# A change to a kernel

A Trainium2 kernel in Tile. Each change is traced through the code before it is run; then its result is given, and at the end why.

## The inputs

From the reference program:

~~~python
D_MODEL = 1024
BATCH = 1
SEQ = 256
DEPTH = 2
N_MIXERS = 2
N_NSA_LAYERS = (DEPTH + 1) // 2
N_DIFF_LAYERS = DEPTH // 2
HEAD_DIM = 64
ROPE_DIM = HEAD_DIM // 4
ROPE_THETA = 500000.0
NSA_HEADS = D_MODEL // HEAD_DIM
NSA_GROUPS = 4
NSA_HPG = NSA_HEADS // NSA_GROUPS
CMP_BLOCK = 32
CMP_STRIDE = 16
CMP_HIDDEN = 2 * HEAD_DIM
SEL_BLOCK = 64
SEL_TOPK = 16
WINDOW = 512
NSA_Q_CHUNK = 64
NSA_Q_W = NSA_HEADS * HEAD_DIM
NSA_KV_W = NSA_GROUPS * HEAD_DIM
NSA_IN = NSA_Q_W + 6 * NSA_KV_W + 3 * NSA_HEADS
DIFF_HEADS = D_MODEL // (2 * HEAD_DIM)
DIFF_V_DIM = 2 * HEAD_DIM
DIFF_W = DIFF_HEADS * 2 * HEAD_DIM
DIFF_IN = 3 * DIFF_W
ATT_BLOCK = 128
D_FF = 4 * D_MODEL
EPS = 1e-6
NEG_INF = -1e30
SEL_FORCE = 1e6
kernel_name = "hybrid_nsa_diffattn_adaln_trunk"
~~~

The reference program's inputs, by name, type and shape:

~~~text
x: float32 [1, 256, 1024]
c: float32 [1, 1024]
positions: int32 [1, 256]
ln_mix_g: float32 [2, 1024]
ln_mlp_g: float32 [2, 1024]
w_ada: float32 [2, 1024, 6144]
b_ada: float32 [2, 6144]
w_mlp_in: float32 [2, 1024, 4096]
w_mlp_out: float32 [2, 4096, 1024]
nsa_w_in: float32 [1, 1024, 2608]
nsa_b_gate: float32 [1, 48]
nsa_q_gain: float32 [1, 64]
nsa_k_gain: float32 [1, 3, 64]
nsa_pe_k: float32 [1, 32, 64]
nsa_w_ck1: float32 [1, 2048, 128]
nsa_w_ck2: float32 [1, 128, 64]
nsa_pe_v: float32 [1, 32, 64]
nsa_w_cv1: float32 [1, 2048, 128]
nsa_w_cv2: float32 [1, 128, 64]
nsa_w_out: float32 [1, 1024, 1024]
diff_w_in: float32 [1, 1024, 3072]
diff_q_gain: float32 [1, 64]
diff_k_gain: float32 [1, 64]
diff_lq1: float32 [1, 64]
diff_lk1: float32 [1, 64]
diff_lq2: float32 [1, 64]
diff_lk2: float32 [1, 64]
diff_subln_g: float32 [1, 128]
diff_w_out: float32 [1, 1024, 1024]
~~~

## The kernel

This version passes the check below. Parts that the changes do not touch are left out, as marked.

~~~python
import math
from contextlib import ExitStack
import concourse.bass as bass
import concourse.tile as tile
from concourse import mybir
from concourse._compat import with_exitstack
F32 = mybir.dt.float32
F32R = mybir.dt.float32r
I32 = mybir.dt.int32
AF = mybir.ActivationFunctionType
ALU = mybir.AluOpType
AX = mybir.AxisListType
PSUM = bass.MemoryType.PSUM
P = 128
D = 1024
KT = D // P
S = 256
DFF = 4096
EPS = 1e-6
NEG = -1e30
LAM_INIT = 0.8 - 0.6 * math.exp(-0.3 * 1)
RND = 12582912.0
INV2PI = 0.15915494309189535
PI2 = (6.28125, 0.0019350051879882812, 3.0199157663446334e-07)
HALF_PI = 1.5707963267948966
@with_exitstack
def body(ctx: ExitStack, tc: tile.TileContext, a):
    nc = tc.nc
    vec, act, pool, pe = nc.vector, nc.scalar, nc.gpsimd, nc.tensor
    cp = ctx.enter_context(tc.tile_pool(name="cp", bufs=1))
    wp = ctx.enter_context(tc.tile_pool(name="wp", bufs=1))
    tp = ctx.enter_context(tc.tile_pool(name="tp", bufs=1))
    ap_ = ctx.enter_context(tc.tile_pool(name="ap", bufs=1))
    sp = ctx.enter_context(tc.tile_pool(name="sp", bufs=1))
    pp = ctx.enter_context(tc.tile_pool(name="pp", bufs=1, space=PSUM))
    def bank(tag="tr"):
        return pp.tile([P, 512], F32, name=tag, tag=tag, bufs={"acc": 4, "sc": 2, "tr": 2}[tag])
    def tmp():
        return tp.tile([P, 512], F32, name="t", tag="t", bufs=8)
    def w4(name, dt=F32):
        return wp.tile([P, 1024], dt, name=name, tag="w", bufs=31)
    def q4():
        return w4("q4").rearrange("p (i s) -> p i s", i=4)
    def z4():
        return w4("z4", F32R).rearrange("p (i s) -> p i s", i=4)
    def small(shape, name, bufs=3, dt=F32):
        return sp.tile(shape, dt, name=name, tag=name, bufs=bufs)
    def split(h, l, src):
        act.copy(h, src)
        vec.tensor_tensor(l, src, h.bitcast(F32), op=ALU.subtract)
    def mm3(out, x, w, start, stop):
        pe.matmul(out, x[0], w[0], start=start, stop=False, skip_group_check=True)
        pe.matmul(out, x[0], w[1], start=False, stop=False, skip_group_check=True)
        pe.matmul(out, x[1], w[0], start=False, stop=stop, skip_group_check=True)
    look, ahead_dma = [3], [16]
    items, units = [], []
    pos = {"dma": 0, "unit": 0}
    def k2(r):
        return r.rearrange("p (k n) -> p k n", k=2)
    def k4(r):
        return r.rearrange("p (k n) -> p k n", k=4)
    def whole(r):
        return r
    def plan(*srcs, n=1024):
        items.append(srcs)
        units.append(("w", len(items) - 1, n))
        return len(units) - 1
    def plan_ada(l, c0, fin):
        st = {}
        for k in range(KT):
            items.append([(whole, a["w_ada"][l, k * P : (k + 1) * P, c0 : c0 + 1024])])
            units.append(("a", len(items) - 1, st, k, fin))
    def plan_ada_pe(src, fin):
        for j in range(4):
            items.append(src(j))
        units.append(("p", len(items) - 4, fin))
    def plan_first(j):
        def src(i):
            w = a["w_ada"][0, 256 * i : 256 * i + 256].rearrange("(k p) n -> p k n", p=P)
            return [((lambda r, e=e: k2(r)[:, :, 256 * e : 256 * e + 256]), w[:, :, c0 : c0 + 256])
                    for e, c0 in enumerate((256 * j, D + 256 * j))]
        def fin(acc):
            cs = ada_cols_pe(acc)
            set_shift(0, 0, 2 * j, cs[:, 0:2])
            set_scale(0, 0, 2 * j, cs[:, 2:4])
        plan_ada_pe(src, fin)
    done = {}
    raws = {}
    def issue(n):
        while pos["dma"] < min(len(items), n):
            i = pos["dma"]
            pos["dma"] += 1
            raws[i] = w4("wr")
            for f, src in items[i]:
                nc.sync.dma_start(f(raws[i]), src)
# ... lines 96 to 133 left out
    def done_to(u, hold=None):
        while pos["unit"] <= u:
            do_unit(hold)
    def use(u):
        ahead = 0
        for v in range(u, len(units)):
            if units[v][0] == "w":
                ahead += 1
                if ahead > look[0] - 1:
                    break
            done_to(v)
        h, l = done.pop(u)
        return lambda c, w: (h[:, c : c + w], l[:, c : c + w])
    def weave(side, fill):
        for n in side:
            for _ in range(n or 0):
                next(fill, None)
        for _ in fill:
            pass
    def chain(*gens):
        for g in gens:
            yield from g
    ident = cp.tile([P, P], F32, name="ident")
    consts = cp.tile([P, 384 + 8 + 34 + 8], F32, name="consts")
# ... lines 158 to 162 left out
    NR = 44
# ... lines 164 to 167 left out
    xt = cp.tile([P, 2, D], F32, name="xt")
# ... lines 169 to 182 left out
    nhalf = cp.tile([P, 1], F32, name="nhalf")
    vec.memset(nhalf, -0.5)
    onesP = cp.tile([P, P], F32, name="onesP")
    vec.memset(onesP, 1.0)
    vec.memset(rows, 0.0)
    condz = cp.tile([P, 8, 32], F32, name="condz")
# ... lines 189 to 191 left out
    def rsqrt_mean(ss, w, shape, name):
        m, r, t = (small(shape, name + c) for c in "mrt")
        vec.tensor_scalar(m, ss, 1.0 / w, EPS, op0=ALU.mult, op1=ALU.add)
        act.activation(t, m, AF.Ln)
        act.activation(r, t, AF.Exp, scale=-0.5)
        vec.tensor_tensor(t, r, r, op=ALU.mult)
        vec.tensor_tensor(t, t, m, op=ALU.mult)
        vec.tensor_scalar(t, t, -0.5, 1.5, op0=ALU.mult, op1=ALU.add)
        vec.tensor_tensor(r, r, t, op=ALU.mult)
        return r
# ... lines 202 to 205 left out
    cex = small([P, 8], "cex", 1)
    act.activation(cex, ccol, AF.Exp, scale=-1.0)
    vec.tensor_scalar(cex, cex, 1.0, None, op0=ALU.add)
    vec.reciprocal(cex, cex)
    cond = cp.tile([P, 8], F32, name="cond")
    vec.tensor_tensor(cond, ccol, cex, op=ALU.mult)
    vec.tensor_copy(condz[:, :, 0], cond)
    modA, modB = {}, {}
    for l in range(2):
        for m in range(2):
            modA[l, m] = cp.tile([P, 8], F32, name=f"mA{l}{m}")
            modB[l, m] = cp.tile([P, 8], F32, name=f"mB{l}{m}")
    gates_row = {}
    def ada_cols_pe(acc):
        bk = bank()
        for b in range(4):
            pe.transpose(bk[:, b * P : (b + 1) * P], acc[:, b * P : (b + 1) * P], ident)
        cs = small([P, 8], "acs", 2)[:, 0:4]
        vec.reduce_sum(cs, bk.rearrange("p (b r s) -> p b r s", b=4, s=32)[:, :, :, 0], axis=AX.X)
        return cs
    def ada_cols(acc):
        bk = bank()
        for c in range(4):
            pe.matmul(bk[32 * c : 32 * c + 32, 0:256], onesP[:, 0:32], acc[:, 256 * c : 256 * c + 256], start=True,
                      stop=True, skip_group_check=True, tile_position=(0, 32 * c))
        row = tmp()[:, 0:256]
        act.copy(row, bk[:, 0:256])
        bk = bank()
# ... lines 234 to 239 left out
    def set_shift(l, m, k0, cs):
        n = cs.shape[1]
        b0 = 48 * l + 24 * m + k0
        vec.tensor_tensor(modB[l, m][:, k0 : k0 + n], cs, bcol[:, b0 : b0 + n], op=ALU.add)
    def set_scale(l, m, k0, cs):
        n = cs.shape[1]
        b0 = 48 * l + 24 * m + 8 + k0
        c0 = 96 + 16 * m + 8 * l + k0
        A = modA[l, m][:, k0 : k0 + n]
        vec.tensor_tensor(A, cs, bcol[:, b0 : b0 + n], op=ALU.add)
        vec.scalar_tensor_tensor(A, A, 1.0, bcol[:, c0 : c0 + n], op0=ALU.add, op1=ALU.mult)
    def fin_shift(l, m):
        return lambda acc: set_shift(l, m, 0, ada_cols(acc))
    def fin_scale(l, m):
        return lambda acc: set_scale(l, m, 0, ada_cols(acc))
    def gate_bias(l, m):
        g = cp.tile([P, D], F32, name="g", tag="g", bufs=1)
        c0 = (2 + 3 * m) * D
        nc.gpsimd.dma_start(g, a["b_ada"][l : l + 1, c0 : c0 + D].to_broadcast([P, D]))
        return g
    def gate_half(g, n, acc):
        bk = bank()
        pe.matmul(bk, onesP, acc, start=True, stop=True)
        ns = slice(n * 512, (n + 1) * 512)
        vec.tensor_tensor(g[:, ns], bk, g[:, ns], op=ALU.add)
    def fin_gate(l, m):
        def f(acc):
            g = gate_bias(l, m)
            for n in range(2):
                gate_half(g, n, acc[:, n * 512 : (n + 1) * 512])
            gates_row[l, m] = g
        return f
    def plan_part_pe(l, m, j):
        g = {}
        def src(n):
            c0 = (3 * m + j) * D + 512 * n
            return lambda i: [(k2, a["w_ada"][l, 256 * i : 256 * i + 256, c0 : c0 + 512]
                               .rearrange("(k p) n -> p k n", p=P))]
        def fin(n):
            def f(acc):
                if j < 2:
                    (set_shift, set_scale)[j](l, m, 4 * n, ada_cols_pe(acc))
                    return
                if n == 0:
                    g[0] = gate_bias(l, m)
                gate_half(g[0], n, acc)
                gates_row[l, m] = g[0]
            return f
        return [lambda n=n: plan_ada_pe(src(n), fin(n)) for n in range(2)]
    def plan_part(l, m, j):
        fin = (fin_shift(l, m), fin_scale(l, m), fin_gate(l, m))[j]
        plan_ada(l, (3 * m + j) * D, fin)
    w_in = a["nsa_w_in"].rearrange("o (k p) n -> p (o k) n", p=P)
    w_dif = a["diff_w_in"].rearrange("o (k p) n -> p (o k) n", p=P)
    w_no = a["nsa_w_out"].rearrange("o (f h i d) n -> (o f) h d i n", f=2, h=2, i=4)
    w_do = a["diff_w_out"].rearrange("o (f i p) n -> p (o f) i n", f=2, i=4)
    def plan_rows(src3, c0, parts=((), (), (), ())):
        us = []
        for i in range(4):
            us.append(plan((k2, src3[:, 2 * i : 2 * i + 2, c0 : c0 + 512])))
            for q in parts[i]:
                q()
        return us
    def plan_nsa_out(f, n):
        return [plan(*[((lambda r, h=h: k2(r[64 * h : 64 * h + 64])), w_no[f, h, :, 2 * e : 2 * e + 2, n * 512 : (n + 1) * 512])
                       for h in range(2)]) for e in range(2)]
    def plan_diff_out(f, n):
        return [plan((k2, w_do[:, f, 2 * e : 2 * e + 2, n * 512 : (n + 1) * 512])) for e in range(2)]
    U = {}
    for k in range(KT):
        if k == 0:
            plan_first(0)
            U["first", 0] = len(units) - 1
        U["kv", k] = [plan((lambda r, n=n: r[:, 0:n], w_in[:, k, c0 : c0 + n]), n=n)
                      for c0, n in ((1024, 1024), (2048, 560))]
        if k in (1, 3, 5):
            plan_first((k + 1) // 2)
            U["first", (k + 1) // 2] = len(units) - 1
    U["q", 0] = plan_rows(w_in, 0)
    g1, h2, c2 = (plan_part_pe(0, m, j) for m, j in ((0, 2), (1, 0), (1, 1)))
    U["q", 1] = plan_rows(w_in, 512, ((), g1[0:1], (), g1[1:2]))
    U["o", 0] = plan_nsa_out(0, 0)
    h2[0]()
    h2[1]()
    U["o", 0] += plan_nsa_out(0, 1)
    c2[0]()
    c2[1]()
    U["o", 1] = plan_nsa_out(1, 0) + plan_nsa_out(1, 1)
    def plan_mlp(l, extra):
        w1 = a["w_mlp_in"][l].rearrange("(k p) n -> p k n", p=P)
        w2 = a["w_mlp_out"][l].rearrange("(f p) n -> p f n", p=P)
        NB = DFF // 512
        def up(b):
            for f2 in range(2):
                c0 = b * 512 + f2 * 256
                U["up", l, b, f2] = [plan((k4, w1[:, 4 * e : 4 * e + 4, c0 : c0 + 256])) for e in range(2)]
        def down(b):
            for n in range(2):
                U["dn", l, b, n] = [plan((k2, w2[:, 4 * b + 2 * e : 4 * b + 2 * e + 2, n * 512 : (n + 1) * 512]))
                                    for e in range(2)]
        up(0)
        for b in range(1, NB):
            up(b)
            if extra and b > 1:
                plan_part(*extra.pop(0))
            down(b - 1)
        down(NB - 1)
    plan_mlp(0, [(0, 1, 2), (1, 0, 0), (1, 0, 1), (1, 1, 0)])
    g1, c2 = (plan_part_pe(1, m, j) for m, j in ((0, 2), (1, 1)))
    fills = {1: g1, 2: c2}
    for j, nm in enumerate(("k", "q", "v", "k", "q", "v")):
        c0 = {"q": 0, "k": 1024, "v": 2048}[nm] + 512 * (j // 3)
        U["d" + nm, j // 3] = plan_rows(w_dif, c0, ((), fills[j][0:1], (), fills[j][1:2]) if j in fills else [()] * 4)
    for f in range(2):
        U["do", f] = plan_diff_out(f, 0) + plan_diff_out(f, 1)
    plan_mlp(1, [(1, 1, 2)])
    def sum_sq(t, n, ss):
        act.activation(tmp(), xt[:, t, n * 512 : (n + 1) * 512], AF.Square, accum_out=ss[:, 0, n : n + 1])
        if n == 0:
            vec.tensor_scalar(ss[:, 1, 0:1], ss[:, 0, 0:1], 1.0 / D, EPS, op0=ALU.mult, op1=ALU.add)
        else:
            vec.scalar_tensor_tensor(ss[:, 1, 1:2], ss[:, 0, 1:2], 1.0 / D, ss[:, 1, 0:1], op0=ALU.mult, op1=ALU.add)
    pows = []
    def norm_rows(t, ss):
        r = small([P, 1], "lnr")
        pows.append(pool.tensor_tensor(r, ss[:, 1, 1:2], nhalf, op=ALU.pow))
        xh = [tmp(), tmp()]
        vec.tensor_scalar(xh[0], xt[:, t, 0:512], r, None, op0=ALU.mult)
        act.mul(xh[1], xt[:, t, 512:1024], r)
        return xh
    bcol = cp.tile([P, P], F32, name="bcol")
    hh = ap_.tile([P, KT, S], F32R, name="hh", tag="hh")
    hl = ap_.tile([P, KT, S], F32R, name="hl", tag="hl")
    hf4 = [w4("hf").rearrange("p (k s) -> p k s", k=4) for _ in range(2)]
    issue(8)
    sss = [small([P, 2, 2], "lnss") for _ in range(2)]
    for t in range(2):
        for n in range(2):
            sum_sq(t, n, sss[t])
# ... lines 379 to 393 left out
    nc.sync.dma_start(consts, a["consts"][:, 128:])
    issue(ahead_dma[0])
    ctx.enter_context(tc.issue_after(pows[-1].ins))
    for r0, n, src in (
# ... lines 398 to 406 left out
    gbg = cp.tile([P, 128], F32, name="gbg")
    for c0, src in ((0, a["nsa_q_gain"][:, 0:16]), (16, a["nsa_k_gain"][0, 1:2, 0:16]), (32, a["nsa_k_gain"][0, 2:3, 0:16]),
                    (48, a["diff_q_gain"][:, 0:16]), (64, a["diff_k_gain"][:, 0:16]), (80, a["nsa_b_gate"])):
        n = src.shape[1]
        nc.gpsimd.dma_start(gbg[:, c0 : c0 + n], src.to_broadcast([P, n]))
    for j, n in enumerate(("diff_lq1", "diff_lq2", "diff_lk1", "diff_lk2")):
        nc.gpsimd.dma_start(rows[40 + j : 41 + j, 0:64], a[n])
    b_kc, b_vc, b_ks = bank("acc"), bank("acc"), bank("acc")
    b_m = [bank("acc"), bank("sc")]
    b_v = [bank("sc"), bank("tr")]
    def modulate(k):
        hk = hf4[k // 4][:, k % 4]
        i = act.activation(hk, hk, AF.Identity, scale=modA[0, 0][:, k : k + 1], bias=modB[0, 0][:, k : k + 1])
        split(hh[:, k], hl[:, k], hk)
        return i
    def kv_products(k):
        wu = [done.pop(u) for u in U["kv", k]]
        def w_(c, n):
            return tuple(z[:, c % 1024 : c % 1024 + n] for z in wu[c // 1024])
        st, sp_ = k == 0, k == KT - 1
        x_ = hh[:, k], hl[:, k]
        for bk, c0 in ((b_kc, 0), (b_vc, 256)):
            for m in range(2):
                mm3(bk[:, m * S : (m + 1) * S], w_(c0 + m * P, P), x_, st and m == 0, sp_)
        yield
        for t in range(2):
            ts = slice(t * P, (t + 1) * P)
            x_ = hh[:, k, ts], hl[:, k, ts]
            mm3(b_ks[:, t * 256 : t * 256 + 256], x_, w_(512, 256), st and t == 0, sp_)
            mm3(b_m[t][:, 0:256], x_, w_(768, 256), st, sp_)
            mm3(b_m[t][:, 256:512], x_, w_(1024, 256), False, sp_)
            mm3(b_v[t][:, 0:304], x_, w_(1280, 304), st, sp_)
        yield
    def rotary():
        ang = small([P, 2, 8], "ang", 1)
# ... lines 442 to 444 left out
        vec.tensor_scalar(kk, ang, INV2PI, RND, op0=ALU.mult, op1=ALU.add)
        vec.tensor_scalar(kk, kk, RND, None, op0=ALU.subtract)
# ... lines 447 to 450 left out
        vec.tensor_tensor(aab, aab, ang, op=ALU.max)
        vec.tensor_scalar(aab, aab, -1.0, HALF_PI, op0=ALU.mult, op1=ALU.add)
        trig = cp.tile([P, 2, 2, 8], F32, name="trig")
# ... lines 454 to 457 left out
    def tables():
        cols = cp.tile([P, NR], F32, name="cols")
# ... lines 460 to 468 left out
        grot = cp.tile([P, 5], F32, name="grot")
        vec.tensor_copy(grot[:, 0:1], cols[:, 33:34])
        vec.tensor_copy(grot[:, 1:5], cols[:, 35:39])
        vec.memset(grot[0:16, :], 1.0)
        vec.memset(grot[64:80, :], 1.0)
        csg = cp.tile([P, 5, 2, 2, 2, 8], F32, name="csg")
        for j in range(5):
            vec.tensor_tensor(csg[:, j].rearrange("p c t r f -> p (c t) r f"),
                              trig.rearrange("p c t f -> p (c t) f")[:, :, None, :].to_broadcast([P, 4, 2, 8]),
                              gr[:, j].rearrange("p (r f) -> p r f", r=2)[:, None].to_broadcast([P, 4, 2, 8]), op=ALU.mult)
        return cols, bg, pe2, gq_full, gk0, subg, grot, csg
    held = []
    done_to(U["first", 0], held)
    done_to(U["kv", 0][0], held)
    while held:
# ... lines 484 to 487 left out
    for k in range(KT):
        g = kv_products(k)
        if k % 2 == 0:
# ... lines 491 to 493 left out
            if k == 4:
                cols, bg, pe2, gq_full, gk0, subg, grot, csg = tables()
            next(g)
            next(g)
            if k < 6:
                done_to(U["first", k // 2 + 1], held)
        elif k < 7:
            next(g)
            held.pop()()
            next(g)
            modulate(k + 1)
            done_to(U["kv", k + 1][-1])
            modulate(k + 2)
        else:
            done_to(U["q", 0][1])
            next(g)
            next(g)
    startup.close()
    ctx.enter_context(tc.issue_after(ld_i.ins))
    def rope(q, j, t, nh):
        q2 = q[:, :, 0:16].rearrange("p h (r f) -> p h r f", r=2)
        A = small([P, 8, 2, 8], "ropeA", 1)[:, 0:nh]
        B = small([P, 8, 2, 8], "ropeB", 1)[:, 0:nh]
        for o, cs in ((A, 0), (B, 1)):
            vec.tensor_tensor(o, q2, csg[:, j, cs, t][:, None, :, :].to_broadcast([P, nh, 2, 8]), op=ALU.mult)
        vec.tensor_tensor(q[:, :, 0:8], A[:, :, 0], B[:, :, 1], op=ALU.subtract)
        vec.tensor_tensor(q[:, :, 8:16], A[:, :, 1], B[:, :, 0], op=ALU.add)
    def head_norms(blocks, j, nh, finish, perm=False, plain=None, fill=1):
        n = nh * 64
        rs, qs = [], []
        for b in blocks:
            sq = tmp()[:, 0:n]
            act.activation(sq, b, AF.Square)
            ss = small([P, 8], "hns")[:, 0:nh]
            vec.reduce_sum(ss, sq.rearrange("p (h d) -> p h d", d=64), axis=AX.X)
            rs.append(rsqrt_mean(ss, 64, [P, nh], f"hn{nh}"))
        yield fill
        for b, r in zip(blocks, rs):
            q = small([P, 512], "qn", 2)[:, 0:n]
            qh, src = (z.rearrange("p (h d) -> p h d", d=64) for z in (q, b))
            if perm:
                for h in range(2):
                    vec.tensor_tensor(qh.rearrange("p (i h) d -> p h i d", h=2)[:, h], src[:, 4 * h : 4 * h + 4],
                                      r[:, 4 * h : 4 * h + 4, None].to_broadcast([P, 4, 64]), op=ALU.mult)
            else:
                vec.tensor_tensor(qh, src, r[:, :, None].to_broadcast([P, nh, 64]), op=ALU.mult)
            qs.append(q)
        yield fill
        if plain is not None:
            for t, q in enumerate(qs):
                bk = bank()
                for i in range(n // P):
                    pe.transpose(bk[:, i * P : (i + 1) * P], q[:, i * P : (i + 1) * P], ident)
                plain(t, bk)
        for t, q in enumerate(qs):
            rope(q.rearrange("p (h d) -> p h d", d=64), j, t, nh)
        yield fill
        for t, q in enumerate(qs):
            bk = bank()
            for i in range(n // P):
                pe.transpose(bk[:, i * P : (i + 1) * P], q[:, i * P : (i + 1) * P], ident)
            finish(t, bk)
    def new_kz():
        k = w4("kz").rearrange("p (g h s) -> p g h s", g=2, h=2)
        for h in range(2):
            pool.memset(k[64 * (1 - h) : 64 * (1 - h) + 64, :, h], 0.0)
        return k
    def to_kz(j, kzs):
        def f(t, bk):
            for i, k in enumerate(kzs):
                for h in range(2):
                    ps_ = slice(64 * h, 64 * h + 64)
                    vec.tensor_scalar(k[ps_, :, h, t * P : (t + 1) * P],
                                      bk[ps_, 2 * i * P : (2 * i + 2) * P].rearrange("p (g s) -> p g s", g=2),
                                      grot[ps_, j : j + 1], None, op0=ALU.mult)
        return f
    def to_q4(dst, gain):
        def f(t, bk):
            act.activation(dst[:, :, t * P : (t + 1) * P], bk.rearrange("p (i s) -> p i s", i=4), AF.Copy, scale=gain)
        return f
    def proj_first(us):
        bks = [bank("acc") for _ in range(2)]
        ws = [use(u) for u in us]
        for t in range(2):
            ts = slice(t * P, (t + 1) * P)
            for k in range(KT):
                mm3(bks[t], (hh[:, k, ts], hl[:, k, ts]), ws[k // 2](k % 2 * 512, 512), k == 0, k == KT - 1)
        return bks
    def proj_rows(us):
        bks = [bank("acc") for _ in range(2)]
        def steps():
            for e, u in enumerate(us):
                w = use(u)
                for k2 in range(2):
                    k = 2 * e + k2
                    for t in range(2):
                        ts = slice(t * P, (t + 1) * P)
                        mm3(bks[t], (hh[:, k, ts], hl[:, k, ts]), w(k2 * 512, 512), k == 0, k == KT - 1)
                yield
        return bks, steps()
    kz = [new_kz() for _ in range(2)]
    vt = [w4("vt") for _ in range(2)]
    vcp = [v[:, 512:1024].rearrange("p (g i d) -> p g i d", g=2, i=4) for v in vt]
    gates = cp.tile([P, 2, 16, 3], F32, name="gates")
    gcmp = cp.tile([P, 2, 16], F32, name="gcmp")
    kcbd = cp.tile([P, 2, 2, 16], F32, name="kcbd")
    pool.memset(kcbd, 0.0)
    kc2 = []
    for bk in (b_kc, b_vc):
        c2 = tmp().rearrange("p (g j) -> p g j", g=4)
        for gp in range(2):
            for h in range(2):
                for par in range(2):
                    src = bk[64 * h : 64 * h + 64, gp * S : gp * S + S].rearrange("p (j r) -> p r j", r=2)[:, par]
                    (act.copy if par else vec.tensor_copy)(c2[64 * par : 64 * par + 64, 2 * gp + h], src)
        kc2.append(c2)
    for br in range(2):
        for t in range(2):
            vps = b_m[t][:, 0:256] if br == 0 else b_v[t][:, 0:256]
            act.copy(vt[t][:, 256 * br : 256 * br + 256], vps)
    def kv_post():
        yield from head_norms([b_ks[:, 0:256], b_ks[:, 256:512]], 1, 4, to_kz(1, kz[0:1]))
        yield from head_norms([b_m[0][:, 256:512], b_m[1][:, 256:512]], 2, 4, to_kz(2, kz[1:2]))
        for t in range(2):
            gz = small([P, 48], "gz", 2)
            vec.tensor_tensor(gz, b_v[t][:, 256:304], bg, op=ALU.add)
            act.activation(gz, gz, AF.Exp, scale=-1.0)
            vec.tensor_scalar(gz, gz, 1.0, None, op0=ALU.add)
            vec.reciprocal(gates[:, t].rearrange("p h j -> p (h j)"), gz)
            vec.tensor_scalar(gcmp[:, t], gates[:, t, :, 0], rowm[:, t : t + 1], None, op0=ALU.mult)
        yield 0
    def compress():
        hb = bank()
        for kv in range(2):
            z = w4("z").rearrange("p (m g c) -> p m g c", m=16, g=4)
            pool.memset(z[:, :, :, 15], 0.0)
            for mh in range(2):
                for g in range(4):
                    vec.tensor_tensor(z[:, 8 * mh : 8 * mh + 8, g, 0:15],
                                      kc2[kv][:, g, 8 * mh : 8 * mh + 120].rearrange("p (c m) -> p m c", m=8),
                                      pe2[kv][:, 8 * mh : 8 * mh + 8][:, :, None].to_broadcast([P, 8, 15]), op=ALU.add)
            zs.append(z)
            yield 0
        for m in range(16):
            for kv in range(2):
                pe.matmul(hb[64 * kv : 64 * kv + 64, 0:P], zs[kv][:, m].rearrange("p g c -> p (g c)"),
                          w1c[2 * kv + m // 8][:, m % 8], start=m == 0, stop=m == 15, skip_group_check=True)
        he = small([P, P], "he", 1)
        act.activation(he, hb[:, 0:P], AF.Exp, scale=-1.0)
        vec.tensor_scalar(he, he, 1.0, None, op0=ALU.add)
        vec.reciprocal(he, he)
        vec.tensor_tensor(he, hb[:, 0:P], he, op=ALU.mult)
        yield 1
        tb = bank()
        pe.transpose(tb[:, 0:P], he, ident)
# ... lines 649 to 651 left out
        vec.tensor_copy(hidv, tb[:, 64:P].rearrange("p (q c) -> p q c", q=2)[:, :, None, :].to_broadcast([P, 2, 4, 32]))
        yield 1
        kb = bank()
        for h in range(2):
            pe.matmul(kb[64 * h : 64 * h + 64, 0:32], w2c[0], hid.rearrange("p (gp h) c -> p h gp c", h=2)[:, h],
                      start=True, stop=True, skip_group_check=True)
        sq = small([P, 32], "csq", 1)
        act.activation(sq, kb[:, 0:32], AF.Square)
        for gp in range(2):
            vb = bank()
            pe.matmul(vb[:, 0:64], hidv[:, gp].rearrange("p i c -> p (i c)"), w2c[1], start=True, stop=True)
            vec.tensor_tensor(vt[gp][:, 512:1024].rearrange("p (e d) -> p e d", e=8),
                              vb[:, 0:64][:, None, :].to_broadcast([P, 8, 64]),
                              own[:, :, None].to_broadcast([P, 8, 64]), op=ALU.mult)
        yield 1
        sb = bank()
        pe.matmul(sb[:, 0:32], bdones, sq, start=True, stop=True)
        rr = rsqrt_mean(sb[:, 0:32], 64, [P, 32], "cr")
        for h in range(2):
            ps_ = slice(64 * h, 64 * h + 64)
            vec.scalar_tensor_tensor(kcbd[ps_, :, h, :], kb[ps_, 0:32].rearrange("p (g c) -> p g c", g=2),
                                     gk0[ps_], rr[ps_].rearrange("p (g c) -> p g c", g=2), op0=ALU.mult, op1=ALU.mult)
# ... lines 674 to 685 left out
    def cmp_branch(hf, qC):
        bk = bank()
        for i in range(4):
            pe.matmul(bk[32 * i : 32 * i + 32, 0:256], kcbd[:, hf].rearrange("p h c -> p (h c)"), qC[:, i], start=True,
                      stop=True, skip_group_check=True, tile_position=(0, 32 * i))
        sT = tmp()[:, 0:256]
        act.copy(sT, bk[:, 0:256])
        bk = bank()
        for t in range(2):
            pe.transpose(bk[:, t * P : (t + 1) * P], sT[:, t * P : (t + 1) * P], ident)
        sc = tmp()[:, 0:256].rearrange("p (t e c) -> p t e c", t=2, e=8)
        bv = bk[:, 0:256].rearrange("p (t e c) -> p t e c", t=2, e=8)
        mx = small([P, 2, 8], "cmx", 2)
        for t in range(2):
            vec.tensor_tensor(sc[:, t], bv[:, t], mcmp[:, t][:, None, :].to_broadcast([P, 8, 16]), op=ALU.add)
        vec.reduce_max(mx, sc, axis=AX.X)
        vec.tensor_tensor(sc, sc, mx[:, :, :, None].to_broadcast([P, 2, 8, 16]), op=ALU.subtract)
        act.activation(sc, sc, AF.Exp, scale=0.125)
        sm = small([P, 2, 8], "csm", 2)
        vec.reduce_sum(sm, sc, axis=AX.X)
        vec.reciprocal(sm, sm)
        gv = gcmp[:, :, 8 * hf : 8 * hf + 8].rearrange("p t (h i) -> p t i h", h=2)
        smv = sm.rearrange("p t (i h) -> p t i h", h=2)
        for t in range(2):
            vec.tensor_tensor(smv[:, t], smv[:, t], gv[:, t], op=ALU.mult)
        vec.tensor_tensor(sc, sc, sm[:, :, :, None].to_broadcast([P, 2, 8, 16]), op=ALU.mult)
        yield 1 - hf
        bk = bank()
        for t in range(2):
            pe.transpose(bk[:, t * P : (t + 1) * P], sc[:, t].rearrange("p e c -> p (e c)"), ident)
        pc = small([P, S], "pcT", 2)
        act.copy(pc, bk[:, 0:256])
        pcs[hf] = pc
    pcs = {}
    T2 = ((0, slice(0, 128)), (1, slice(128, 384)))
    def score_banks(q, k):
        p0, p1 = bank("sc"), bank("sc")
        pe.matmul(p0[:, 0:256], q[:, 0:P], k[:, :, 0:P], start=True, stop=True)
        pe.matmul(p1, q[:, P:S], k, start=True, stop=True)
        return p0, p1
    def mask_max(bks, pr, mx):
        for t, (bk, w, m) in enumerate(zip(bks, (P, S), (cmask[:, P:], cmask))):
            for h in range(2):
                vec.tensor_tensor_reduce(pr[:, h, T2[t][1]], bk[:, h * w : (h + 1) * w], m, 1.0, -3e38, ALU.add, ALU.max,
                                         mx(h, t))
    class Pair:
        def __init__(s, hf, i, qT):
            s.hf, s.i, s.qT = hf, i, qT
            s.mx, s.nb, s.sm = (small([P, 2, 2, 2], n) for n in ("mx", "nb", "sm"))
            s.pr = ap_.tile([P, 2, 2, 384], F32, name="pr", tag="pr", bufs=2)
            s.pts = {}
        def scores(s, br):
            mask_max(score_banks(s.qT[:, s.i], kz[br][:, s.hf]), s.pr[:, br],
                     lambda h, t: s.mx[:, br, h, t : t + 1])
            vec.tensor_scalar(s.nb[:, br], s.mx[:, br], -0.125, None, op0=ALU.mult)
        def exps(s, br):
            for h in range(2):
                for t, sl in T2:
                    act.activation(s.pr[:, br, h, sl], s.pr[:, br, h, sl], AF.Exp, scale=0.125,
                                   bias=s.nb[:, br, h, t : t + 1], accum_out=s.sm[:, br, h, t : t + 1])
        def norms(s, br):
            vec.reciprocal(s.sm[:, br], s.sm[:, br])
            a0 = 8 * s.hf + s.i
            vec.tensor_tensor(s.sm[:, br], s.sm[:, br],
                              gates[:, :, a0 : a0 + 5 : 4, 1 + br].rearrange("p t h -> p h t"), op=ALU.mult)
        def scale(s, br, h):
            for t, sl in T2:
                vec.tensor_scalar(s.pr[:, br, h, sl], s.pr[:, br, h, sl], s.sm[:, br, h, t : t + 1], None, op0=ALU.mult)
        def trans(s, br, h):
            tb = bank()
            for e in range(3):
                pe.transpose(tb[:, e * P : (e + 1) * P], s.pr[:, br, h, e * P : (e + 1) * P], ident)
            pt = small([P, 384], "pT", 4)
            act.copy(pt, tb[:, 0:384])
            s.pts[br, h] = pt
        def values(s, oh, ol):
            ob = bank()
            g0 = 2 * s.hf
            for br in range(2):
                for h in range(2):
                    vs = slice(256 * br + 64 * (g0 + h), 256 * br + 64 * (g0 + h) + 64)
                    pe.matmul(ob[64 * h : 64 * h + 64, 0:256], vt[0][:, vs], s.pts[br, h][:, 0:256], start=br == 0,
                              stop=False, skip_group_check=True)
                for h in range(2):
                    vs = slice(256 * br + 64 * (g0 + h), 256 * br + 64 * (g0 + h) + 64)
                    pe.matmul(ob[64 * h : 64 * h + 64, P:S], vt[1][:, vs], s.pts[br, h][:, 256:384], start=False,
                              stop=False, skip_group_check=True)
            for h in range(2):
                pe.matmul(ob[64 * h : 64 * h + 64, 0:256], vcp[s.hf][:, h, s.i], pcs[s.hf], start=False, stop=True,
                          skip_group_check=True)
            split(oh[:, s.i], ol[:, s.i], ob[:, 0:256])
    def pairs(hf, qT, prev=None):
        for i in range(4):
            cur = Pair(hf, i, qT)
            cur.scores(0)
            yield 0
            if prev is not None:
                for h in range(2):
                    prev.scale(0, h)
                    prev.trans(0, h)
            cur.scores(1)
            cur.exps(0)
            yield 1 if hf == 0 or i > 0 else 0
            if prev is not None:
                for h in range(2):
                    prev.scale(1, h)
                    prev.trans(1, h)
                yield 0
                prev.values(*o4[prev.hf])
            cur.exps(1)
            cur.norms(0)
            cur.norms(1)
            prev = cur
        left.append(prev)
    def drain(prev):
        yield 1
        for br in range(2):
            for h in range(2):
                prev.scale(br, h)
                prev.trans(br, h)
        yield 1
        prev.values(*o4[prev.hf])
    left = []
    def out_proj(o, us0, us1, g, l, m):
        bks = [[bank("acc") for _ in range(2)] for _ in range(2)]
        def one(f, n, e, w, t):
            for i in (2 * e, 2 * e + 1):
                ts = slice(t * P, (t + 1) * P)
                mm3(bks[t][n], (o[f][0][:, i, ts], o[f][1][:, i, ts]), w((i - 2 * e) * 512, 512), f == 0 and i == 0,
                    f == 1 and i == 3)
        def first():
            for n in range(2):
                for e in range(2):
                    w = use(us0[2 * n + e])
                    for t in range(2):
                        one(0, n, e, w, t)
                    yield
        def second():
            ws = [use(u) for u in us1]
            for t in range(2):
                for n in range(2):
                    for e in range(2):
                        one(1, n, e, ws[2 * n + e], t)
                    yield t, n
        return bks, first(), second()
    def residual(t, n, bk, g):
        ns = slice(n * 512, (n + 1) * 512)
        y = tmp()
        vec.tensor_tensor(y, bk, g[:, ns], op=ALU.mult)
        vec.tensor_tensor(xt[:, t, ns], xt[:, t, ns], y, op=ALU.add)
    def prenorm(l, m, t, ss):
        xh = norm_rows(t, ss)
        ts = slice(t * P, (t + 1) * P)
        for q in range(2):
            bk = bank()
            for j in range(4):
                pe.transpose(bk[:, j * P : (j + 1) * P], xh[q][:, j * P : (j + 1) * P], ident)
            h4 = tmp().rearrange("p (j s) -> p j s", j=4)
            for j in range(4):
                k = 4 * q + j
                act.activation(h4[:, j], bk[:, j * P : (j + 1) * P], AF.Identity, scale=modA[l, m][:, k : k + 1],
                               bias=modB[l, m][:, k : k + 1])
            qs = slice(4 * q, 4 * q + 4)
            vec.tensor_copy(hh[:, qs, ts], h4)
            vec.tensor_tensor(hl[:, qs, ts], h4, hh[:, qs, ts].bitcast(F32), op=ALU.subtract)
    def sublayer_end(steps, bks, g, l, m):
        for t, n in steps:
            if n == 0:
                ss = small([P, 2, 2], "lnss")
            residual(t, n, bks[t][n], gates_row[g])
            sum_sq(t, n, ss)
            if n == 1:
                prenorm(l, m, t, ss)
    def mlp(l):
        NB = DFF // 512
        hid = {}
        acc = [[bank("acc") for _ in range(2)] for _ in range(2)]
        def relu2(bk):
            r = tmp()
            act.activation(r, bk, AF.Relu)
            s2 = tmp()
            act.activation(s2, r, AF.Square)
            return s2
        def up_first(zh, zl):
            ws = [[use(u) for u in U["up", l, 0, f2]] for f2 in range(2)]
            for t in range(2):
                ts = slice(t * P, (t + 1) * P)
# ... lines 873 to 882 left out
        def up(b):
            zh, zl = z4(), z4()
            if b:
                bks = [bank("sc") for _ in range(2)]
            if b == 0:
                up_first(zh, zl)
            else:
                for f2 in range(2):
                    for e, u in enumerate(U["up", l, b, f2]):
                        w = use(u)
                        for k4_ in range(4):
                            k = 4 * e + k4_
                            for f in range(2):
                                mm3(bks[f2][:, f * S : (f + 1) * S], w(k4_ * 256 + f * P, P), (hh[:, k], hl[:, k]),
                                    k == 0 and f == 0, k == KT - 1)
                    fs = slice(2 * f2, 2 * f2 + 2)
                    split(zh[:, fs].rearrange("p f s -> p (f s)"), zl[:, fs].rearrange("p f s -> p (f s)"),
                          relu2(bks[f2]))
            hid[b] = (zh, zl)
        def down_part(b, zs, t, n, e, w):
            ts = slice(t * P, (t + 1) * P)
            for f in (2 * e, 2 * e + 1):
                mm3(acc[t][n], (zs[0][:, f, ts], zs[1][:, f, ts]), w((f - 2 * e) * 512, 512), b == 0 and f == 0,
                    b == NB - 1 and f == 3)
        def down(b):
            zs = hid.pop(b)
            for n in range(2):
                for e, u in enumerate(U["dn", l, b, n]):
                    w = use(u)
                    for t in range(2):
                        down_part(b, zs, t, n, e, w)
        def last():
            zs = hid.pop(NB - 1)
            ws = [[use(u) for u in U["dn", l, NB - 1, n]] for n in range(2)]
            for t in range(2):
                for n in range(2):
                    for e in range(2):
                        down_part(NB - 1, zs, t, n, e, ws[n][e])
                    yield t, n
        look[0], ahead_dma[0] = 6, 14
        up(0)
        for b in range(1, NB):
            up(b)
            down(b - 1)
        return acc, last()
    look[0], ahead_dma[0] = 4, 10
    bq0, g0 = proj_rows(U["q", 0])
    weave(chain(kv_post(), compress()), g0)
    o4 = [(z4(), z4()) for _ in range(2)]
    bq1, g1 = proj_rows(U["q", 1])
    qT0, qC0 = q4(), q4()
    weave(chain(head_norms(bq0, 0, 8, to_q4(qT0, grot[:, 0:1]), True, to_q4(qC0, gq_full)), cmp_branch(0, qC0),
                pairs(0, qT0)), g1)
    qT1, qC1 = q4(), q4()
    bks, first, second = out_proj(o4, U["o", 0], U["o", 1], None, 0, 1)
    weave(chain(head_norms(bq1, 0, 8, to_q4(qT1, grot[:, 0:1]), True, to_q4(qC1, gq_full), 0), cmp_branch(1, qC1),
                pairs(1, qT1, left.pop()), (x for _ in range(1) for x in drain(left.pop()))), first)
    sublayer_end(second, bks, (0, 0), 0, 1)
    acc, last = mlp(0)
    sublayer_end(last, acc, (0, 1), 1, 0)
    look[0], ahead_dma[0] = 5, 10
    o4 = [(z4(), z4()) for _ in range(2)]
    lp = small([64, 2], "lp", 1)
    vec.tensor_tensor(lp, cols[0:64, 40:42], cols[0:64, 42:44], op=ALU.mult)
    lps = bank()
    pe.matmul(lps[:, 0:2], onesP[0:64, :], lp, start=True, stop=True)
    le = small([P, 2], "le", 1)
    act.activation(le, lps[:, 0:2], AF.Exp)
    nlam = cp.tile([P, 1], F32, name="nlam")
    vec.tensor_tensor(nlam, le[:, 0:1], le[:, 1:2], op=ALU.subtract)
    vec.tensor_scalar(nlam, nlam, LAM_INIT, -1.0, op0=ALU.add, op1=ALU.mult)
    class Head:
        def __init__(s, h, qT):
            s.h, s.i, s.qT = h, h % 4, qT
            s.mx, s.nb, s.sm = (small([P, 2, 2], n) for n in ("dmx", "dnb", "dsm"))
            s.pr = ap_.tile([P, 2, 2, 384], F32, name="pr", tag="pr", bufs=2)[:, 0]
        def scores(s):
            mask_max(score_banks(s.qT[:, s.i], kz[s.h // 2][:, s.h % 2]), s.pr, lambda c, t: s.mx[:, t, c : c + 1])
            vec.tensor_scalar(s.nb, s.mx, -0.125, None, op0=ALU.mult)
        def exps(s):
            for c in range(2):
                for t, sl in T2:
                    act.activation(s.pr[:, c, sl], s.pr[:, c, sl], AF.Exp, scale=0.125, bias=s.nb[:, t, c : c + 1],
                                   accum_out=s.sm[:, t, c : c + 1])
        def combine(s):
            vec.reciprocal(s.sm, s.sm)
            vec.tensor_scalar(s.sm[:, :, 1], s.sm[:, :, 1], nlam, None, op0=ALU.mult)
            for t, sl in T2:
                vec.tensor_scalar(s.pr[:, 0, sl], s.pr[:, 0, sl], s.sm[:, t, 0:1], None, op0=ALU.mult)
                vec.scalar_tensor_tensor(s.pr[:, 0, sl], s.pr[:, 1, sl], s.sm[:, t, 1:2], s.pr[:, 0, sl],
                                         op0=ALU.mult, op1=ALU.add)
        def trans(s):
            tb = bank()
            for e in range(3):
                pe.transpose(tb[:, e * P : (e + 1) * P], s.pr[:, 0, e * P : (e + 1) * P], ident)
            s.pt = small([P, 384], "pT", 4)
            act.copy(s.pt, tb[:, 0:384])
        def values(s):
            ob = bank()
            hs = slice(s.h * P, (s.h + 1) * P)
            pe.matmul(ob[:, 0:P], s.pt[:, 0:P], vt[0][:, hs], start=True, stop=True)
            pe.matmul(ob[:, P:S], s.pt[:, P : 2 * P], vt[0][:, hs], start=True, stop=False)
            pe.matmul(ob[:, P:S], s.pt[:, 2 * P : 3 * P], vt[1][:, hs], start=False, stop=True)
            sq = tmp()[:, 0:P]
            ss = small([P, 2], "dss")
            for t in range(2):
                act.activation(sq, ob[:, t * P : (t + 1) * P], AF.Square, accum_out=ss[:, t : t + 1])
            r = rsqrt_mean(ss, 128, [P, 2], "dn")
            s.on = small([P, 512], "qn", 2)[:, 0:256].rearrange("p (t d) -> p t d", t=2)
            for t in range(2):
                vec.tensor_scalar(s.on[:, t], ob[:, t * P : (t + 1) * P], r[:, t : t + 1], None, op0=ALU.mult)
        def finish(s):
            bk = bank()
            for t in range(2):
                pe.transpose(bk[:, t * P : (t + 1) * P], s.on[:, t], ident)
            oh, ol = (z[:, s.i] for z in o4[s.h // 4])
            act.activation(oh, bk[:, 0:256], AF.Copy, scale=subg)
            vec.scalar_tensor_tensor(ol, bk[:, 0:256], subg, oh.bitcast(F32), op0=ALU.mult, op1=ALU.subtract)
    def heads(hs, qT, fill):
        live = []
        for h in list(hs) + [None] * 3:
            live.insert(0, Head(h, qT) if h is not None else None)
            del live[4:]
            c = live + [None] * (4 - len(live))
            if c[0]:
                c[0].scores()
            if c[1]:
                c[1].combine()
                c[1].trans()
            if c[0]:
                c[0].exps()
            yield fill
            if c[3]:
                c[3].finish()
            if c[2]:
                c[2].values()
    def v_evac(j, bks):
        for t in range(2):
            act.copy(vt[t][:, 512 * j : 512 * j + 512], bks[t])
        yield 0
    kz = [new_kz() for _ in range(4)]
    vt = [w4("vt") for _ in range(2)]
    bk0 = proj_first(U["dk", 0])
    bq0, gq = proj_rows(U["dq", 0])
    weave(head_norms(bk0, 4, 8, to_kz(4, kz[0:2])), gq)
    bv0, gv = proj_rows(U["dv", 0])
    qT0 = q4()
    weave(head_norms(bq0, 3, 8, to_q4(qT0, grot[:, 3:4])), gv)
    bk1, gk = proj_rows(U["dk", 1])
    weave(v_evac(0, bv0), gk)
    bq1, gq = proj_rows(U["dq", 1])
    bq1s = bq1
    weave(chain(head_norms(bk1, 4, 8, to_kz(4, kz[2:4])), heads(range(0, 2), qT0, 1)), gq)
    bv1, gv = proj_rows(U["dv", 1])
    qT1 = q4()
    weave(chain(head_norms(bq1, 3, 8, to_q4(qT1, grot[:, 3:4])), heads(range(2, 4), qT0, 1)), gv)
    bks, first, second = out_proj(o4, U["do", 0], U["do", 1], None, 1, 1)
    weave(chain(v_evac(1, bv1), heads(range(4, 8), qT1, 1)), first)
    sublayer_end(second, bks, (1, 0), 1, 1)
    acc, last = mlp(1)
    ov = a["out"].rearrange("o (t p) d -> p (o t) d", p=P)
    for t, n in last:
        residual(t, n, acc[t][n], gates_row[1, 1])
        ns = slice(n * 512, (n + 1) * 512)
        nc.sync.dma_start(ov[:, t, ns], xt[:, t, ns])
def shape_constants():
    import numpy as np
    c = np.zeros((P, 512 + 8 + 34 + 8), np.float32)
    c[:, 0:128] = np.eye(P)
    p = np.arange(P)
    c[:, 256:384] = np.where(p[None, :] <= p[:, None], 0.0, NEG)
    c[:, 384:512] = (p[None, :] // 64) == (p[:, None] // 64)
    c[:, 512:520] = np.float32(500000.0) ** (-np.arange(0, 16, 2, dtype=np.float32) / np.float32(16))
    for t in range(2):
        tok = t * P + p
        for j in range(16):
            ok = (16 * j + 31 <= tok) & (j < 15)
            c[:, 520 + 16 * t + j] = np.where(ok, 0.0, NEG)
        c[:, 552 + t] = tok >= 31
    for e in range(8):
        c[:, 554 + e] = (p // 32 == e % 4) & (p // 16 % 2 == e // 4)
    return c
_INS = ['x', 'c', 'positions', 'ln_mix_g', 'ln_mlp_g', 'w_ada', 'b_ada', 'w_mlp_in', 'w_mlp_out', 'nsa_w_in',
# ... lines 1066 to 1068 left out
def kernel(**inputs):
    import numpy as np
    import concourse.bacc as bacc
    from concourse.bass_utils import run_bass_kernel_spmd
    nc = bacc.Bacc("TRN2", target_bir_lowering=False, num_devices=1)
    arrays, args = {}, {}
    def add(name, arr):
        arrays[f"in_{name}_dram"] = arr
        args[name] = nc.dram_tensor(f"in_{name}_dram", arr.shape, mybir.dt.from_np(arr.dtype),
                                    kind="ExternalInput").ap()
# ... lines 1079 to 1081 left out
    args["out"] = nc.dram_tensor("out_0_dram", (1, S, D), F32, kind="ExternalOutput").ap()
# ... lines 1083 to 1087 left out
~~~

## The check

Each version is built for the chip and then run in the instruction-level simulator with its race detector on. The run must end, and the outputs must be finite and agree with the reference within bounds. A version can fail by a data race, a semaphore race, a deadlock, NaN or inf, wrong values, a read of memory that it has not written, or a refusal by the build. The simulator fills memory that was never written with NaN and refuses most reads of bytes that still belong to an earlier tile. Tile gives a tile its slot at its first write; tiles of one tag take their slots in the order in which the code first writes them, while other ready work may be reordered; a deadlock over slots is found when the kernel is built.

## Change 1, to the kernel above

~~~diff
--- before.py
+++ after.py
@@ -563,9 +563,9 @@
             for i, k in enumerate(kzs):
                 for h in range(2):
                     ps_ = slice(64 * h, 64 * h + 64)
-                    vec.tensor_scalar(k[ps_, :, h, t * P : (t + 1) * P],
-                                      bk[ps_, 2 * i * P : (2 * i + 2) * P].rearrange("p (g s) -> p g s", g=2),
-                                      grot[ps_, j : j + 1], None, op0=ALU.mult)
+                    act.activation(k[ps_, :, h, t * P : (t + 1) * P],
+                                   bk[ps_, 2 * i * P : (2 * i + 2) * P].rearrange("p (g s) -> p g s", g=2), AF.Copy,
+                                   scale=grot[ps_, j : j + 1])
         return f
     def to_q4(dst, gain):
         def f(t, bk):
@@ -940,7 +940,7 @@
     sublayer_end(second, bks, (0, 0), 0, 1)
     acc, last = mlp(0)
     sublayer_end(last, acc, (0, 1), 1, 0)
-    look[0], ahead_dma[0] = 5, 10
+    look[0], ahead_dma[0] = 5, 8
     o4 = [(z4(), z4()) for _ in range(2)]
     lp = small([64, 2], "lp", 1)
     vec.tensor_tensor(lp, cols[0:64, 40:42], cols[0:64, 42:44], op=ALU.mult)
@@ -998,10 +998,10 @@
             oh, ol = (z[:, s.i] for z in o4[s.h // 4])
             act.activation(oh, bk[:, 0:256], AF.Copy, scale=subg)
             vec.scalar_tensor_tensor(ol, bk[:, 0:256], subg, oh.bitcast(F32), op0=ALU.mult, op1=ALU.subtract)
-    def heads(hs, qT, fill):
+    def heads(qTs):
         live = []
-        for h in list(hs) + [None] * 3:
-            live.insert(0, Head(h, qT) if h is not None else None)
+        for h in list(range(8)) + [None] * 3:
+            live.insert(0, Head(h, qTs[h // 4]) if h is not None else None)
             del live[4:]
             c = live + [None] * (4 - len(live))
             if c[0]:
@@ -1011,11 +1011,16 @@
                 c[1].trans()
             if c[0]:
                 c[0].exps()
-            yield fill
+            yield 1
             if c[3]:
                 c[3].finish()
             if c[2]:
                 c[2].values()
+    def take(g, n):
+        for _ in range(n):
+            f = next(g, None)
+            if f is not None:
+                yield f
     def v_evac(j, bks):
         for t in range(2):
             act.copy(vt[t][:, 512 * j : 512 * j + 512], bks[t])
@@ -1028,16 +1033,17 @@
     bv0, gv = proj_rows(U["dv", 0])
     qT0 = q4()
     weave(head_norms(bq0, 3, 8, to_q4(qT0, grot[:, 3:4])), gv)
+    qTs = [qT0]
+    hd = heads(qTs)
     bk1, gk = proj_rows(U["dk", 1])
-    weave(v_evac(0, bv0), gk)
+    weave(chain(v_evac(0, bv0), take(hd, 1)), gk)
     bq1, gq = proj_rows(U["dq", 1])
-    bq1s = bq1
-    weave(chain(head_norms(bk1, 4, 8, to_kz(4, kz[2:4])), heads(range(0, 2), qT0, 1)), gq)
+    weave(chain(head_norms(bk1, 4, 8, to_kz(4, kz[2:4])), take(hd, 2)), gq)
     bv1, gv = proj_rows(U["dv", 1])
-    qT1 = q4()
-    weave(chain(head_norms(bq1, 3, 8, to_q4(qT1, grot[:, 3:4])), heads(range(2, 4), qT0, 1)), gv)
+    qTs.append(q4())
+    weave(chain(head_norms(bq1, 3, 8, to_q4(qTs[1], grot[:, 3:4])), take(hd, 1)), gv)
     bks, first, second = out_proj(o4, U["do", 0], U["do", 1], None, 1, 1)
-    weave(chain(v_evac(1, bv1), heads(range(4, 8), qT1, 1)), first)
+    weave(chain(v_evac(1, bv1), take(hd, 9)), first)
     sublayer_end(second, bks, (1, 0), 1, 1)
     acc, last = mlp(1)
     ov = a["out"].rearrange("o (t p) d -> p (o t) d", p=P)
~~~

### Trace

1. The hunks, in order.
- `to_kz`: the scaled copy from PSUM `bk` (tag "tr") into `kz` moves from VectorE to ScalarE.
- `ahead_dma[0]` for layer 1 goes from 10 to 8; tag "w", 31 slots.
- `heads` becomes one generator over heads 0 to 7, reading `qTs[h // 4]`; tags "pr", "pT", "qn", "tr", "sc", "dmx".
- `yield fill` becomes `yield 1`.
- New helper `take`.
- The four `weave` calls draw 1, 2, 1 and 9 steps from `hd`; the second `q4()` goes into `qTs`.

2. The activation in `to_kz`. Input `bk[ps_, ...]` is fp32 PSUM of shape [64, 2, 128]; output `k[ps_, :, h, ...]` is fp32 SBUF of the same shape; `scale` is `grot[ps_, j : j + 1]`, shape [64, 1]. All three start at partition `64 * h`. The Trainium skill, "ScalarE: Activation LUTs", states that the instruction computes func(scale * in + bias) and that the scale may be a per-partition pointer. Copy with that scale gives the former product. `grot` columns 1 to 4 are written in `tables()` before any `head_norms`. No other engine now reads `bk`. The zero halves still come from `pool.memset` on the other 64 partitions. The operands are legal and the values are unchanged.

3. Generator steps. Call k of `next(hd)` runs the tail of trip k-2 (`finish` of c[3], `values` of c[2]) and the front of trip k-1. S is scores, C is combine with trans, E is exps, V is values, F is finish.
- Call 1 (after `v_evac(0)`): S0, E0.
- `head_norms(bk1)` writes `kz[2:4]`.
- Call 2: S1, C0, E1. Call 3: S2, C1, E2.
- `head_norms(bq1)` writes `qTs[1]`.
- Call 4: V0; S3, C2, E3.
- `v_evac(1)`.
- Call 5: F0, V1; S4, C3, E4. Call 6: F1, V2; S5, C4, E5.
- Call 8: F3, V4; S7, C6, E7. Call 9: F4, V5; C7. Call 10: F5, V6. Call 11: F6, V7.
- Call 12: F7, then the generator ends and `next` returns None. Call 13 returns None.

The total is 1+2+1+9 = 13 calls against 12 needed, so F7 is traced before `second`.

4. Data for the moved reads. `Head(4, qTs[1])` is built in call 5, after `qTs.append(q4())` and after `to_q4(qTs[1], ...)` has written both token halves. S0 reads `qT0` and `kz[0]`, written in earlier weaves. S4 reads `kz[2]`, written before call 2. V0 reads `vt[t][:, 0:128]`, written by `v_evac(0)`. V4 reads columns 512:640, written by `v_evac(1)`. Each of these has its writer ahead of it.

5. Slots inside the pipeline.
- "pr", 2 slots: S2 needs the slot of head 0, whose last read is trans in call 2, ahead of call 3.
- "pT", 4 slots: pt0 is written in call 2, pt1 in call 3, pt2 in call 4; V0 reads pt0 at the start of call 4. In trace order two are live at most.
- "dmx", "dnb", "dsm", 3 slots: head h is done at C(h), one call later.
- "qn", 2 slots: the danger is an `s.on` held across a `head_norms`, which needs both slots. The first `values` comes in call 4, after the last `head_norms`. From there on0 is written in call 4 and read by F0 in call 5, before on1 is written.
- "tr" and "sc": each bank is read out within the method that takes it.

None of these forms a cycle.

6. "acc", 4 slots. `first` writes four banks and needs `bq1` and `bv1` released. `bq1` is read by `head_norms`, `bv1` by `v_evac(1)`, both traced before any step of `first`. The banks are free in time.

7. Tag "w". The heads' live set (`kz`, `vt`, `qT0`, `qTs[1]`, `o4`) grows where `qT0` now lives to S3 in call 4 and `kz` slots fill as before. The prefetch shrinks by two raw tiles. `do_unit` is left out, so the total of 31 cannot be formed here.

8. The last weave: `weave(chain(v_evac(1, bv1), take(hd, 9)), first)`. `weave` runs `next(fill, None)` n times right after each yielded n. `v_evac` yields 0, and each call of `hd` yields 1. `first` steps through (n, e) = (0,0), (0,1), (1,0), (1,1), and `one(0, n, e, w, t)` reads
`mm3(bks[t][n], (o[f][0][:, i, ts], o[f][1][:, i, ts]), ...)` for `i in (2 * e, 2 * e + 1)`.
The writer is `finish`: `oh, ol = (z[:, s.i] for z in o4[s.h // 4])`, so `o4[0][·][:, i]` comes only from F(i). Before the change, heads 0 to 3 drained fully in the two earlier weaves, because each `heads` call ended with three None trips. Are F0 to F3 still ahead of their readers?

9. By hand.
- Call 5 traces F0, then yields. Fill step 1, (0,0), reads i = 0 and i = 1. Index 0 is written. Index 1 is written by F1 in call 6, which is traced later.
- Call 6 traces F1. Fill step 2, (0,1), reads i = 2 and 3. F2 comes in call 7, F3 in call 8.
- Call 7 traces F2. Fill step 3, (1,0), reads i = 0 and 1, both written.
- Call 8 traces F3. Fill step 4, (1,1), reads i = 2 and 3, both written.

Steps 1 and 2 read columns 256:512 and 512:1024 of the two `z4` tiles before any writer under that name. `o4` was freshly made for layer 1, and no memset covers it. Dependencies follow trace order, so F1, F2 and F3 become writes after these reads and wait for them.

10. What the bytes hold. The tiles have slots, since F0 wrote columns 0:256 first, so the matmuls build and run. The slots belong to tag "w", whose 31 slots have turned over many times through the layer-0 weight stream. Columns 256:1024 therefore still belong to an earlier tile, and the simulator refuses such a read. It is not a race, because the read and the later write are ordered, only in the wrong direction. There is no cycle either: the fill matmuls need only F0, weights and free banks, and F1 follows them.

11. Remaining readers. `second` reads `o4[1]` for i = 0 to 3 after F4 to F7 (step 3), and is sound.

12. Weighing. The engine change, the prefetch depth and the small tags close, and the "w" count cannot be formed. The fault certain on every schedule is the first `mm3` of `first` at i = 1, which reads `o4[0][0][:, 1, 0:128]` before F1 writes it. The run should stop there on a read of bytes still held by an earlier tile. NaN or wrong values would come only later. A build-time deadlock over "w" slots would come earlier but is not shown by the printed lines.

Verdict before the run: it reads memory that it has not written, or goes out of bounds (chance of passing: 2 in 100).

### Result

The version read memory that it had not written, or went out of bounds.

~~~text
RuntimeError: Attempt to read data for sbuf tensor z4_4378 (id: 727) accessed memory that's potentially conflicting with
  - wl_4956 (line 41, id: 851)
~~~

## Trying a fix

Steps 8 to 10 found it: z4_4378 is a tile of o4[0], read before F1 to F3 fill it; wl_4956, allocated at line 41 in w4, shares tag "w". Only the last weave needs pacing: fill (0,0) after F1, (0,1) after F3.

~~~diff
--- before.py
+++ after.py
@@ -1044,5 +1044,5 @@
     weave(chain(head_norms(bq1, 3, 8, to_q4(qTs[1], grot[:, 3:4])), take(hd, 1)), gv)
     bks, first, second = out_proj(o4, U["do", 0], U["do", 1], None, 1, 1)
-    weave(chain(v_evac(1, bv1), take(hd, 9)), first)
+    weave(chain(v_evac(1, bv1), (k % 2 for k, _ in enumerate(take(hd, 4))), take(hd, 5)), first)
     sublayer_end(second, bks, (1, 0), 1, 1)
     acc, last = mlp(1)
~~~

Calls 5 to 8 now yield 0, 1, 0, 1, so fill steps 1 and 2 follow F1 and F3; calls 9 and 10 bring steps 3 and 4. F7 still precedes second. The last heads take no new "w" tiles besides o4, and delaying the fills holds back further weight tiles. The remaining risk is a "w" slot cycle through the left-out do_unit, since o4[0] now gets its slots later than before the change. Chance of passing: 83 in 100.

The patched version passed the check.

The run confirms that the patch cures the fault and that no "w" slot cycle stops this version, though `do_unit` is left out; the patched version was not run on a chip. The patch draws no fill step after calls 5 and 7: step 1 comes one call later, and steps 2, 3 and 4 come two calls later. The 1, 2, 1, 9 draw stays, split 4 and 5. The `to_kz` and `ahead_dma` hunks are not proven alone.

## Why change 1 failed

The rule comes from the code: Tile draws dependencies in trace order, so `finish` of head i has to be traced before any `mm3` of `first` reads `o4[0][·][:, i]`. In the passing kernel each `heads` call drained through `[None] * 3`, so heads 0 to 3 were finished before `first` began.

A chip would meet the fault too: the matmuls would add products of stale bytes into `bks[t][0]` (not run).

The trace in hindsight. Steps 8 and 9 decided it: the call schedule of step 3 set against `first` puts the read at i = 1 before `finish` of head 1, and step 10 gave the kind of failure.

Step 7 is false in "`qT0` now lives to S3 in call 4" as growth: before the change, `heads(range(2, 4), qT0, 1)` also read `qT0` after `head_norms(bq1, ...)` in the same weave, so its life is not stretched past that weave.

Step 7 rested on the left-out `do_unit`. The results settle that doubt: the failing version was built and ran as far as the refused read, and the patched version ran to its end, so no deadlock over "w" slots was found in either.

To carry over. When a generator that writes data is interleaved with its consumer, as when drained pipeline loops are merged into one, number the generator calls and check, for each consumer step, that the stage writing each slice it reads has already been traced.
